# A change to a kernel

A Trainium2 kernel in raw Bass. Each change is traced through the code before it is run; then its result is given, and at the end why.

## The inputs

From the reference program:

~~~python
D_MODEL = 1024
BATCH = 1
SEQ = 128
DEPTH = 2
DEC_BATCH = 1
DEC_SEQ = 512
PAST_LEN = 128
GRID_W = 64
D_MIX = D_MODEL
D_ATTN = D_MIX // 2
D_CONV = D_MIX - D_ATTN
N_HEADS = 4
HEAD_DIM = D_ATTN // (2 * N_HEADS)
V_DIM = 2 * HEAD_DIM
CONV_W = 3
D_FF = 2816
ROPE_BASE = 10000.0
EPS = 1e-6
Q_BLOCK = 128
N_MOD = 6
D_IN = 3 * D_ATTN + 3 * D_CONV
SPLITS = (D_ATTN, 2 * D_ATTN, 3 * D_ATTN, 3 * D_ATTN + D_CONV, 3 * D_ATTN + 2 * D_CONV)
kernel_name = 'hybrid_diffattn_shortconv_dit_step'
_drawn_inputs = setup_inputs
def setup_inputs(seed: int = 0) -> dict:
    key = jax.random.key(seed)
    ks = jax.random.split(key, 24)
    f32 = jnp.float32
    nrm = lambda k, shape, s: jax.random.normal(k, shape, f32) * s
    return {
        'x_prompt': nrm(ks[0], (BATCH, SEQ, D_MODEL), 1.0),
        'x_sample': nrm(ks[1], (DEC_BATCH, DEC_SEQ, D_MODEL), 1.0),
        'cache_k': nrm(ks[2], (DEC_BATCH, DEPTH, PAST_LEN, N_HEADS, 2, HEAD_DIM), 1.0),
        'cache_v': nrm(ks[3], (DEC_BATCH, DEPTH, PAST_LEN, N_HEADS, V_DIM), 1.0),
        'c': nrm(ks[4], (DEC_BATCH, D_MODEL), 1.0),
        'c_ctx': nrm(ks[5], (D_MODEL,), 1.0),
        'w_mod': nrm(ks[6], (DEPTH, D_MODEL, N_MOD * D_MODEL), D_MODEL ** -0.5),
        'b_mod': nrm(ks[7], (DEPTH, N_MOD * D_MODEL), 0.02),
        'norm1_g': 1.0 + nrm(ks[8], (DEPTH, D_MODEL), 0.02),
        'w_in': nrm(ks[9], (DEPTH, D_MODEL, D_IN), D_MODEL ** -0.5),
        'q_norm_g': 1.0 + nrm(ks[10], (DEPTH, HEAD_DIM), 0.02),
        'k_norm_g': 1.0 + nrm(ks[11], (DEPTH, HEAD_DIM), 0.02),
        'lambda_q1': nrm(ks[12], (DEPTH, HEAD_DIM), 0.1),
        'lambda_k1': nrm(ks[13], (DEPTH, HEAD_DIM), 0.1),
        'lambda_q2': nrm(ks[14], (DEPTH, HEAD_DIM), 0.1),
        'lambda_k2': nrm(ks[15], (DEPTH, HEAD_DIM), 0.1),
        'subln_g': 1.0 + nrm(ks[16], (DEPTH, V_DIM), 0.02),
        'conv_w': nrm(ks[17], (DEPTH, CONV_W, D_CONV), CONV_W ** -0.5),
        'conv_norm_g': 1.0 + nrm(ks[18], (DEPTH, D_CONV), 0.02),
        'w_out': nrm(ks[19], (DEPTH, D_MIX, D_MODEL), D_MIX ** -0.5),
        'norm2_g': 1.0 + nrm(ks[20], (DEPTH, D_MODEL), 0.02),
        'w_up': nrm(ks[21], (DEPTH, D_MODEL, 2 * D_FF), D_MODEL ** -0.5),
        'ffn_conv_w': nrm(ks[22], (DEPTH, CONV_W, 2 * D_FF), CONV_W ** -0.5),
        'w_down': nrm(ks[23], (DEPTH, D_FF, D_MODEL), D_FF ** -0.5),
    }
def setup_inputs(seed=0):
    import zlib
    import numpy as np
    out = dict(_drawn_inputs(seed))
    spreads = {}
    factors = {'norm1_g': 2.932,
     'q_norm_g': 8.0,
     'lambda_q1': 3.171,
     'lambda_q2': 4.166,
     'lambda_k2': 5.615,
     'subln_g': 6.35,
     'conv_norm_g': 5.401,
     'norm2_g': 3.163}
    for name, (base, spread) in spreads.items():
        noise = np.random.default_rng([zlib.crc32(name.encode()), seed]).standard_normal(out[name].shape)
        drawn = base * np.exp(spread * noise) if base else spread * noise
        out[name] = __import__('jax').numpy.asarray(drawn.astype(out[name].dtype))
    for name, factor in factors.items():
        out[name] = (out[name] * factor).astype(out[name].dtype)
    return out
~~~

## The kernel

This version passes the check below. Parts that the changes do not touch are left out, as marked.

~~~python
import math
from contextlib import ExitStack
import concourse.bass as bass
import numpy as np
from concourse import mybir
F32 = mybir.dt.float32
F32R = mybir.dt.float32r
ALU = mybir.AluOpType
ACT = mybir.ActivationFunctionType
AX = mybir.AxisListType
ds = bass.ds
P = 128
D = 1024
KT = D // P
DEPTH = 2
SEQ, DEC, PAST = 128, 512, 128
NH, HD, VD = 4, 64, 128
D_ATTN = D_CONV = 512
FF = 2816
NMOD = 6
GRID_W = 64
EPS = 1e-6
SCALE = HD ** -0.5
T = 644
HALF = T // 2
C_PROMPT, C_SAMPLE = 1, 130
TOK_TILES = [C_PROMPT] + [C_SAMPLE + P * i for i in range(DEC // P)]
NT = len(TOK_TILES)
PIECES = [(C_PROMPT, SEQ, 0, C_PROMPT, 0), (C_SAMPLE, HALF - C_SAMPLE, 0, C_SAMPLE, 1),
          (HALF, C_SAMPLE + DEC - HALF, 1, 0, 1)]
TILE_CUTS = [(t, max(c0, h * HALF) - c0, min(c0 + P, (h + 1) * HALF) - max(c0, h * HALF), h, max(c0 - h * HALF, 0))
             for t, c0 in enumerate(TOK_TILES) for h in range(2) if max(c0, h * HALF) < min(c0 + P, (h + 1) * HALF)]
B_RMS = [(5, 6), (5, 6), (3, 4)]
B_SUM, C_SUM = 6, 400
N_KEY = PAST + DEC
TILE_SEQ = [0] + [1] * (DEC // P)
K_PROMPT, K_PAST, K_SAMPLE = 0, SEQ, SEQ + PAST
UC = 256
SLOT = KT * UC
QC, KH = 512, KT // 2
# ... lines 41 to 51 left out
BLK = KH * P
DW = 2 * P
MOD_PRE = 8
MOD_LAYER = 24
MOD_RING = MOD_LAYER - 8
# ... lines 57 to 63 stand in the diff
LAST = DEPTH - 1
GAP_A = [10] * LAST + [6]
def load_order(l):
    mod = [("mod", j) for j in range(MOD_LAYER)]
    split = [("split", n) for n in range(N_SPLIT)]
# ... lines 69 to 77 left out
ORDER = [load_order(l) for l in range(DEPTH)]
# ... lines 79 to 115 left out
V_BMOD, V_N1, V_N2, V_CONV, V_CNG, V_SUB, V_FFN = 0, 48, 56, 64, 76, 80, 128
# ... lines 117 to 119 left out
HALVES = 24
N_SMALL = 15
YT_BANKS = [6, 7, 0, 1, 3, 4, 2, 5, 6, 7]
YT_WAITS = {0: 4, 2: 6, 4: 7, NT: KT}
OT_BANKS = [2, 3, 4, 0, 1]
MOD_BANK = 7
# ... lines 126 to 136 stand in the diff
    return 2 if h == GAP_A[l] + 1 else MOD_BANK
LAM_INIT = [0.8 - 0.6 * math.exp(-0.3 * i) for i in range(DEPTH)]
def hybrid_step(nc, x_prompt, x_sample, cache_k, cache_v, c_sample, c_ctx, w_mod, b_mod, norm1_g, w_in, q_norm_g,
                k_norm_g, lambda_q1, lambda_k1, lambda_q2, lambda_k2, subln_g, conv_w, conv_norm_g, w_out,
                norm2_g, w_up, ffn_conv_w, w_down, ident_in, rope_in, y_prompt, y_sample, new_k, new_v):
    ctx = ExitStack()
    with ctx:
        def sb(name, shape, dt=F32, scope=None):
            return (scope or ctx).enter_context(nc.sbuf_tensor(name, shape, dt))
        def sem(name):
            return ctx.enter_context(nc.semaphore(name))
        x = sb("x", [P, KT, T])
        raw_all = sb("raw_all", [P, 9 * BLK])
        early = ExitStack()
        pre_w = sb("pre_w", [P, MOD_PRE // 2, SLOT], scope=early)
# ... lines 152 to 158 left out
        tmp = sb("tmp", [P, 2, T])
        ident = sb("ident", [P, P])
        ones = sb("ones", [P, P])
        junk = sb("junk", [P, VD])
        rope = sb("rope", [P, 2, 4, HD])
        vecs = sb("vecs", [P, DEPTH, V_N])
        modv = sb("modv", [P, NMOD, KT, 2])
        gain = sb("gain", [P, KT, 2])
        cT = sb("cT", [P, KT, QUAD])
        mod_row = sb("mod_row", [P, 2 * UC])
        qkg = sb("qkg", [P, 2, DEPTH, HD])
        neglam = sb("neglam", [P, DEPTH])
        lam_s = sb("lam_s", [P, 4])
# ... lines 172 to 180 left out
        brow = sb("brow", [1, 768], scope=early)
        lamb = sb("lamb", [P, 4, DEPTH, HD], scope=early)
        lamp = sb("lamp", [P, 2, DEPTH, HD], scope=early)
        xsq = sb("xsq", [P, NT, D], scope=early)
        early.close()
        mix = ExitStack()
        h_hi = sb("h_hi", [P, KT, T], F32R, scope=mix)
        h_lo = sb("h_lo", [P, KT, T], F32R, scope=mix)
        first = ExitStack()
        mod_q = sb("mod_q", [P, 4, SLOT], scope=first)
        first.close()
        aT = sb("aT", [P, N_KEY], scope=mix)
        rope_q = sb("rope_q", [P, 2, 2, 4, HD], scope=mix)
        qT = sb("qT", [P, NH, NT * P], scope=mix)
        kT = sb("kT", [P, NH, K_SAMPLE + DEC], scope=mix)
        v = sb("v", [P, 6, D_ATTN], scope=mix)
# ... lines 197 to 202 stand in the diff
        rt = sb("rt", [P, 2, D_ATTN], scope=prep)
        kc = sb("kc", [P, D_ATTN], scope=prep)
        prep.close()
        stage = ExitStack()
        xin = sb("xin", [P, NT, D], scope=stage)
        stage.close()
        att = ExitStack()
        probs = sb("probs", [P, 2, 2, N_KEY], scope=att)
        o = sb("o", [P, ROUNDS, VD], scope=att)
        att.close()
        mix.close()
        mlp = ExitStack()
        hc_hi = sb("hc_hi", [P, KH, 4, HALF], F32R, scope=mlp)
        hc_lo = sb("hc_lo", [P, KH, 4, HALF], F32R, scope=mlp)
        early_gap = ExitStack()
# ... lines 218 to 223 left out
        gap.close()
        ub = sb("ub", [P, 2, T], scope=mlp)
        cen = tmp
        gt = sb("gt", [P, T], scope=mlp)
# ... lines 228 to 230 left out
        ub_held = sb("ub_held", [P, 2, T], scope=mlp)
        plain = ExitStack()
        g_early = sb("g_early", [P, 2, 2, T], scope=plain)
        hfull = sb("hfull", [P, KT, T], scope=plain)
        plain.close()
        gg = sb("gg", [P, CHUNKS[0], 2, T], F32R, scope=mlp)
        mlp.close()
# ... lines 238 to 244 stand in the diff
        raw_f = raw_all[:, :]
        raw_b = raw_all[:, :].rearrange("p (b n) -> p b n", n=BLK)
        whi_f, wlo_f = (t[:, :, :].rearrange("p b n -> p (b n)") for t in (w_hi, w_lo))
        whi_b, wlo_b = (t.rearrange("p (b n) -> p b n", n=BLK) for t in (whi_f, wlo_f))
        hb_hi, hb_lo = (t[:, :, :, :].rearrange("p k s n -> p k (s n)") for t in (hc_hi, hc_lo))
        hfv = hfull[:, :, :].rearrange("p k (h n) -> p k h n", h=2)
        mf = modv[:, :, :, :].rearrange("p v t s -> p (v t s)")
        raw_full = [sem("raw_full0"), sem("raw_full1")]
        pre_full = [sem("pre_full%d" % u) for u in range(MOD_PRE)]
        hi_done = [sem("hi_done0"), sem("hi_done1")]
        split_full = [sem("split_full0"), sem("split_full1")]
        unit_done = [sem("unit_done0"), sem("unit_done1")]
        mod_used = sem("mod_used")
        row_read, modT_full, mod_ready = sem("row_read"), sem("modT_full"), sem("mod_ready")
# ... lines 259 to 262 left out
        const_ready, silu_c, setup_full, setup_read = (sem("const_ready"), sem("silu_c"), sem("setup_full"),
                                                       sem("setup_read"))
        lam_ready, lam_exp, cT_ready = sem("lam_ready"), sem("lam_exp"), sem("cT_ready")
        xT_full, xT_read = sem("xT_full"), sem("xT_read")
# ... lines 267 to 269 left out
        diag_ready, rb_full = sem("diag_ready"), sem("rb_full")
        tmp_ready, hh_ready, h_ready = sem("tmp_ready"), sem("hh_ready"), sem("h_ready")
        qkv_full, qkv_read, qsq_ready, qsum_ready, qrms_ready, qk_ready, qkT_full, qkT_read, v_ready = (
            sem(s) for s in ("qkv_full", "qkv_read", "qsq_ready", "qsum_ready", "qrms_ready", "qk_ready",
# ... lines 274 to 303 left out
        def usable(l, n):
            return l * SPLIT_SLOT + n // 2 + 2
# ... lines 306 to 316 left out
        def _(sp):
# ... lines 318 to 341 left out
            for l in range(DEPTH):
# ... lines 343 to 346 left out
                def split_unit(n):
                    if n < C_U + 6:
                        if n < C_U:
                            load(n % 2, w_in_v, l * KT + n % 2 * KH, KH, n // 2 * QC, QC)
                        else:
                            pair, kind = divmod(n - C_U, 3)
                            col = 3 * D_ATTN + D_CONV * (1, 2, 0)[kind] + pair * UC
# ... lines 354 to 449 left out
                def down_block(c, q):
# ... lines 451 to 459 left out
                    k0 = l * (FF // P) + CH0[c]
# ... lines 461 to 481 left out
        def _(pool):
# ... lines 483 to 486 left out
            for l in range(DEPTH):
# ... lines 488 to 493 left out
                pool.wait_ge(mod_used, MOD_LAYER * l + MOD_PRE + 4)
# ... lines 495 to 499 left out
                def add_block(dst, src, which):
                    pool.dma_start(raw_f[:, BLK * dst:BLK * (dst + 1)], raw_f[:, BLK * src:BLK * (src + 1)],
                                   accum_op=ALU.add).then_inc(sum_full[which], 16)
# ... lines 503 to 520 left out
            pool.wait_ge(out_done, 16 * DEPTH)
            pool.wait_ge(nk_out, 16 * DEPTH)
# ... lines 523 to 531 left out
        def _(pe):
            mm = nc.tensor.matmul
            def gemm(out, b, kt, width, col, mov_hi, mov_lo):
                wh = w_hi[:, b, 0:kt * width].rearrange("p (t n) -> p t n", n=width)
                wl = w_lo[:, b, 0:kt * width].rearrange("p (t n) -> p t n", n=width)
                for k in range(kt):
                    mm(out, wh[:, k, col:col + P], mov_hi(k), start=k == 0, stop=False)
                    mm(out, wh[:, k, col:col + P], mov_lo(k), start=False, stop=False)
                    ins = mm(out, wl[:, k, col:col + P], mov_hi(k), start=False, stop=k == kt - 1)
                return ins
            def mod_sum(l, h, u, b, landed_at):
                if b == "x" or b == "t":
                    pe.wait_ge(modx_full if b == "x" else modt_full, 32 * (l + 1))
                    wu = (mod_x if b == "x" else mod_t)[:, u, :].rearrange("p (t n) -> p t n", n=UC)
                    if b == "t" and u == 0:
                        pe.wait_ge(mod_ready, MOD_LAYER_G * l + h + MOD_PRE_G)
                elif b == "q":
                    pe.wait_ge(modq_full[2 * h + u], 16 * (l + 1))
                    wu = mod_q[:, 2 * h + u, :].rearrange("p (t n) -> p t n", n=UC)
# ... lines 551 to 557 stand in the diff
                else:
                    pe.wait_ge(raw_full[b], landed_at)
                    wu = raw[:, b, :].rearrange("p (t n) -> p t n", n=UC)
                    if u == 0:
                        pe.wait_ge(mod_ready, MOD_LAYER_G * l + h + MOD_PRE_G)
                for part in range(2):
                    for q in range(4):
                        k = 4 * part + q
                        ins = mm(ps[QUAD * q:QUAD * (q + 1), mod_bank(l, h), u * UC:(u + 1) * UC], cT[:, k, :],
                                 wu[:, k, :], start=part == 0, stop=part == 1)
                ins.then_inc(mod_used, 1)
            def mod_turn(l, h):
                if l is None:
                    pe.wait_ge(row_read, PRE_ORDER.index(h) + 1)
                else:
                    pe.wait_ge(row_read, MOD_LAYER_G * l + h + (MOD_PRE_G + 1))
                for t in range(4):
                    ins = nc.tensor.transpose(ps[:, mod_bank(l, h), t * P:(t + 1) * P],
                                              mod_row[:, t * P:(t + 1) * P], ident[:, :])
                ins.then_inc(modT_full, 1)
            def stat(l, which):
                pe.wait_ge(ssq_ready, 3 * l + (1 + which))
                for last, part in enumerate((ssq, sq)):
                    if last and which != 1:
                        pe.wait_ge(sq_ready, 16 * l + KT * (1 + which // 2))
                    for t in range(NT):
                        c0 = C_SUM + NT * last + t
# ... lines 585 to 587 left out
            def spread(l, which):
                for t, off, n, h, p0 in TILE_CUTS:
                    if off == 0:
                        pe.wait_ge(diag_ready, 3 * NT * l + (NT * which + t + 1))
                    ins = mm(ps[:, B_RMS[which][h], p0:p0 + n], ones[:, :], diag[:, t * P + off:t * P + off + n],
                             start=True, stop=True)
                    if off + n == P:
                        ins.then_inc(rb_full, 1)
            pe.sem_inc(unit_done[0], 1)
            pe.sem_inc(unit_done[1], 1)
            pe.sem_inc(stat_full, 1)
            def pre_sum(h):
                for u in range(2):
                    mod_sum(None, h, u, None, None)
# ... lines 602 to 612 left out
            nc.tensor.transpose(ps[:, 7, 0:P], crow[:, :], ident[:, :]).then_inc(setup_full, 1)
            pe.wait_ge(x_in, 32)
            for j in range(2):
                for t in range(4):
                    ins = nc.tensor.transpose(ps[:, j, t * P:(t + 1) * P],
# ... lines 618 to 624 stand in the diff
            pe.wait_ge(ffn_in, 64)
            pe.wait_ge(xT_read, 2 + KT)
            for l in range(DEPTH):
                for r in range(3):
                    ins = nc.tensor.transpose(ps[:, 2 + l, r * P:(r + 1) * P], vrow[:, l, r, :], ident[:, :])
                ins.then_inc(setup_full, 1)
# ... lines 631 to 658 stand in the diff
                        mod_turn(l, h - 1)
                    elif t % 2:
                        r = mod_raw(l, 2 * h + u)
                        mod_sum(l, h, u, r % 2, landed(l, r))
# ... lines 663 to 689 stand in the diff
                ins.then_inc(qkT_full, 1)
                for p in range(1, 3):
                    pe.wait_ge(split_full[0], l * SPLIT_SLOT + 2 + p)
                    for t in range(NT):
                        pe.wait_ge(qkv_read, 2 * NT * l + NT * p + (t + 1 - NT))
                        qkv_unit(0, t)
# ... lines 696 to 703 left out
                    pe.wait_ge(split_full[1], l * SPLIT_SLOT + 2 + p)
# ... lines 705 to 707 left out
                def conv_half(i):
                    n = C_U + i // 4
                    b, tile, h = n % 2, (i % 4) // 2, i % 2
                    if i % 4 == 0:
                        pe.wait_ge(split_full[b], usable(l, n))
# ... lines 713 to 721 left out
                    ins.then_inc(unit_done[b] if i % 4 == 3 else conv_full, 1)
                def qk_scores(i):
# ... lines 724 to 728 left out
                    for s in range(2):
                        if t == 0:
                            parts, k0 = [(0, SEQ)], K_PROMPT
                        else:
                            parts, k0 = ([(512, N_KEY), (0, 512)], [(384, N_KEY), (0, 384)])[s], K_PAST
# ... lines 734 to 784 left out
                def out_unit(n, b):
                    def chain(j, h, k0=0, k1=KT):
                        wh, wl = (half[:, b, :].rearrange("p (t n) -> p t n", n=UC)[:, :, j * P:(j + 1) * P]
# ... lines 788 to 849 left out
                def gate_tile(g, k):
                    wh, wl = (half[:, g, :].rearrange("p (s t n) -> p s t n", s=2, n=P) for half in (w_hi, w_lo))
# ... lines 852 to 871 left out
                def product(b, part, bank, first):
                    out = ps[:, bank, 0:HALF]
                    hh, hl, slot = (hc_hi, hc_lo, part) if part < T1 else (ht_hi, ht_lo, part - T1)
                    for k in range(KH):
                        c0 = BLK * b + P * k
# ... lines 877 to 921 left out
                def down(c, m, k0, k1):
                    kf, b = CHUNKS[c], m // 2 % 2
                    wh, wl = (half[:, b, 0:kf * DW].rearrange("p (t n) -> p t n", n=DW)[
# ... lines 925 to 961 left out
            for j in range(2 * NT):
                kh, t = divmod(j, NT)
                if j in YT_WAITS:
                    pe.wait_ge(x_ready, 16 * DEPTH + YT_WAITS[j])
# ... lines 966 to 972 left out
        def _(act):
            A = nc.scalar.activation
            def rows(l, h):
                if l is None:
                    n = PRE_ORDER.index(h)
                    act.wait_ge(mod_used, 2 * n + 2)
                    if n:
                        act.wait_ge(modT_full, n)
                else:
                    act.wait_ge(mod_used, MOD_LAYER * l + (MOD_PRE + 2 * h + 2))
                A(mod_row[:, :], ps[:, mod_bank(l, h), :], ACT.Copy).then_inc(row_read, 1)
# ... lines 984 to 1005 left out
            A(crow[:, :], crow[:, :], ACT.Silu).then_inc(silu_c, 1)
            act.sem_inc(sq_ready, KT)
            act.wait_ge(x_in, 32)
            for t in range(NT):
                ins = A(xsq[:, t, :], xin[:, t, :], ACT.Square, accum_out=rms5[:, t:t + 1])
            ins.then_inc(sum_ready, 1)
            def rms_of(l, which, scale):
                act.wait_ge(sum_ready, 3 * l + (1 + which))
                A(rms5[:, :], rms5[:, :], ACT.Sqrt, bias=eps[:, :], scale=scale).then_inc(rms_ready, 1)
            rms_of(0, 0, 1.0 / D)
            def split_hi_of(l, n, i=None, size=SLOT):
                b = n % 2
                act.wait_ge(raw_full[b], at(landed(l, raw_of(l, n)), i, 32))
                act.wait_ge(unit_done[b], at(l * SPLIT_SLOT + (n // 2 + 1), i))
                if l and n < 2:
                    act.wait_ge(dn_done, dm(l - 1, len(CHUNKS) - 1, 5 + 2 * n) + 1)
# ... lines 1022 to 1052 stand in the diff
                        dst = kT[:, :, K_PAST:K_PAST + P]
                    elif n <= NT:
                        dst = qT[:, :, (n - 1) * P:n * P]
                    else:
                        t = n - 1 - NT
                        c0 = K_PROMPT if t == 0 else K_SAMPLE + (t - 1) * P
                        dst = kT[:, :, c0:c0 + P]
                    act.wait_ge(qkT_full, 11 * l + (n + 1))
                    A(dst, ps[:, bank, :].rearrange("p (s n) -> p s n", n=P), ACT.Copy).then_inc(qkT_read, 1)
                def item(p, t):
                    if t < NT - 1:
                        act.wait_ge(qkv_full, 12 * l + (4 * p + t + 1))
                    else:
                        act.wait_ge(unit_done[1], done(l, 2 * p + 1))
                    n = NT * p + t
                    A(sq[:, 0:D_ATTN], ps[:, t, :], ACT.Square).then_inc(qsq_ready, 1)
                    if n >= 2:
                        act.wait_ge(qk_ready, 2 * NT * l + (n - 1))
                    A(qraw[:, n % 2, :], ps[:, t, :], ACT.Copy).then_inc(qkv_read, 1)
                    act.wait_ge(qsum_ready, 2 * NT * l + (n + 1))
                    A(st8[:, n % 2, :], st8[:, n % 2, :], ACT.Sqrt, bias=eps[:, :], scale=1.0 / HD
# ... lines 1074 to 1076 left out
                for p in range(3):
                    if p == 1:
                        qk_copy(0)
                    for t in range(NT):
                        if t == NT - 1 and p:
# ... lines 1082 to 1102 stand in the diff
                        else:
                            act.wait_ge(unit_done[1], done(l, 2 * p + 1))
                        A(v[:, t + (t > 0), :], ps[:, t, :], ACT.Copy).then_inc(v_ready, 1)
                for i in range(HALVES):
                    unit, tile, h = i // 4, (i % 4) // 2, i % 2
                    if i % 4 == 0 and unit:
                        split_hi(C_U + unit + 1)
                    if unit % 3 == 0:
                        if i == 12:
                            act.wait_ge(xb_read, 16 * l + 8)
                        if i % 4 == 3:
                            act.wait_ge(unit_done[unit % 2], done(l, C_U + unit))
                        else:
                            act.wait_ge(conv_full, 18 * l + (3 * unit + i % 4 + 1))
                        A(cgb[:, tile, h * HALF:(h + 1) * HALF], ps[:, h, 0:HALF], ACT.Copy).then_inc(cg_read, 1)
                    if 1 <= i < ROUNDS + 1:
                        w = P if (i - 1) % NT == 0 else N_KEY
                        act.wait_ge(aT_full, ROUNDS * l + i)
                        A(aT[:, 0:w], probsT[:, 0:w], ACT.Copy).then_inc(aT_ready, 1)
                    if i < ROUNDS:
# ... lines 1123 to 1127 left out
                        for s in range(2):
                            ins = A(probs[:, i % 2, s, 0:w], scores[:, s * N_KEY:s * N_KEY + w], ACT.Exp,
                                    bias=nbias[:, i % 2, s:s + 1], scale=SCALE,
                                    accum_out=sums[:, i % 2, s:s + 1])
                        ins.then_inc(exp_done, 1)
                    if 2 <= i < ROUNDS + 2:
# ... lines 1134 to 1138 left out
                        if r == ROUNDS - 1:
                            act.drain()
                            A(ssq_o[:, :], ssq_o[:, :], ACT.Sqrt, bias=eps[:, :], scale=1.0 / VD
                              ).then_inc(orms_ready, 1)
                for t in range(NT):
                    c0 = TOK_TILES[t]
# ... lines 1145 to 1150 left out
                for h in range(2):
                    for k in range(4):
                        act.wait_ge(tmp_ready, NORMED * l + (NORM1 + 4 * h + k + 1))
# ... lines 1154 to 1156 left out
                        ins.then_inc(hh_ready, 1)
# ... lines 1158 to 1172 left out
                def h_full(k):
                    act.wait_ge(xr_ready, KT * l + k + 1)
                    for c0, n, s in ((C_PROMPT, SEQ, 0), (C_SAMPLE, DEC, 1)):
                        ins = A(hfull[:, k, c0:c0 + n], hfull[:, k, c0:c0 + n], ACT.Identity,
                                bias=modv[:, 3, k, s:s + 1], scale=gain[:, k, s:s + 1])
# ... lines 1178 to 1344 left out
        def _(dve):
            V = nc.vector
            def mod_post(l, h):
                dve.wait_ge(modT_full, PRE_ORDER.index(h) + 1 if l is None else MOD_LAYER_G * l + (MOD_PRE_G + h + 1))
                vec = h // 2 if l is None else (h // 2 + 2) % NMOD
                c0 = vec * KT + 4 * (h % 2)
                if l is None:
                    bias = vecs[:, 0, V_BMOD + c0:V_BMOD + c0 + 4]
                elif h < 8:
                    bias = vecs[:, l, V_BMOD + c0:V_BMOD + c0 + 4]
                else:
                    bias = vecs[:, l + 1, V_BMOD + c0:V_BMOD + c0 + 4]
                half = modv[:, vec, 4 * (h % 2):4 * (h % 2) + 4, :]
                V.tensor_reduce(half, ps[:, mod_bank(l, h), :].rearrange("p (t q m) -> p t m q", q=4, m=QUAD)[
                    :, :, 0:2, :], axis=AX.X, op=ALU.add)
                dve.drain()
                V.tensor_tensor(half, half, bias.unsqueeze(2).broadcast_to([P, 4, 2]), ALU.add
                                ).then_inc(mod_ready, 1)
            V.memset(crow[:, :], 0.0)
            dve.drain()
# ... lines 1365 to 1369 left out
            dve.drain()
            dve.sem_inc(const_ready, 1)
            for b in range(2):
                dve.sem_inc(split_full[b], 1)
# ... lines 1374 to 1377 left out
            dve.wait_ge(setup_full, 1)
            V.tensor_copy(cT[:, :, 0:2].rearrange("p t s -> p s t"),
                          ps[:, 7, 0:2 * KT].rearrange("p (s t) -> p s t", s=2)).then_inc(setup_read, 1)
            dve.drain()
# ... lines 1382 to 1386 left out
            for k in range(KT):
                dve.wait_ge(xT_full, k + 3)
                V.tensor_copy(x[:, k, C_SAMPLE:C_SAMPLE + DEC], ps[:, (2 + k) % 5, :]).then_inc(xT_read, 1)
            def reciprocals_of(l, which):
                if l or which:
                    dve.wait_ge(stat_full, 3 * l + (1 + which))
                    V.tensor_reduce(rms5[:, :], ps[:, B_SUM, C_SUM:C_SUM + 2 * NT].rearrange(
                        "p (a t) -> p t a", a=2), axis=AX.X, op=ALU.add).then_inc(sum_ready, 1)
                dve.wait_ge(rms_ready, 3 * l + (1 + which))
                V.reciprocal(rms5[:, :], rms5[:, :])
                dve.drain()
                for t in range(NT):
                    V.tensor_scalar(diag[:, t * P:(t + 1) * P], ident[:, :], rms5[:, t:t + 1], None, ALU.mult
                                    ).then_inc(diag_ready, 1)
            reciprocals_of(0, 0)
            def split_lo_of(l, n, i=None, size=SLOT):
                b = n % 2
                dve.wait_ge(hi_done[b], at(l * SPLIT_SLOT + (n // 2 + 1), i))
                V.tensor_tensor(w_lo[:, b, 0:size], raw[:, b, 0:size], w_hi[:, b, 0:size].bitcast(F32),
                                ALU.subtract).then_inc(split_full[b], 1)
            for l in range(DEPTH):
                dve.wait_ge(setup_full, 2 + l)
                V.tensor_copy(vecs[:, l, :], ps[:, 2 + l, 0:V_N]).then_inc(setup_read, 1)
            dve.wait_ge(setup_full, 4)
            V.tensor_copy(qkg[:, :, :, :].rearrange("p a l n -> p (a l n)"), ps[:, 4, 0:256]
                          ).then_inc(setup_read, 1)
            V.tensor_copy(lamb[:, :, :, :].rearrange("p a l n -> p (a l n)"), ps[:, 7, :]).then_inc(setup_read, 1)
            dve.drain()
            mod_post(None, 0)
            split_lo_of(0, 0)
# ... lines 1417 to 1428 stand in the diff
                    split_lo_of(l, n, i, size)
                def gains(vec, gain_col, k0=0, k1=KT):
                    V.scalar_tensor_tensor(out=gain[:, k0:k1, :], in0=modv[:, vec + 1, k0:k1, :], scalar=1.0,
                                           in1=vecs[:, l, gain_col + k0:gain_col + k1].unsqueeze(2).broadcast_to(
# ... lines 1433 to 1465 stand in the diff
                        V.memset(buf[:, :, a:e].bitcast(F32), 0.0)
                dve.drain()
                if l:
                    gains(0, V_N1)
# ... lines 1470 to 1502 stand in the diff
                    dve.wait_ge(qsq_ready, 2 * NT * l + (n + 1))
                    V.tensor_reduce(st8[:, n % 2, :], groups(sq[:, 0:D_ATTN]), axis=AX.X, op=ALU.add
                                    ).then_inc(qsum_ready, 1)
                for p in range(3):
                    if p:
                        split_lo(2 * p + 2)
                        mod_post(l, 2 * p)
# ... lines 1510 to 1521 stand in the diff
                        dve.wait_ge(qrms_ready, 2 * NT * l + (n + 1))
                        V.reciprocal(st8[:, n % 2, :], st8[:, n % 2, :])
                        dve.drain()
                        V.tensor_tensor(groups(q), groups(q),
                                        st8[:, n % 2, :].unsqueeze(2).broadcast_to([P, 8, HD]), ALU.mult)
                        dve.drain()
                        if t < NT - 1:
                            group_sums(n + 1)
                        if t == 0:
                            V.tensor_tensor(groups(qn[:, 0, :]), groups(q),
                                            qkg[:, p, l, :].unsqueeze(1).broadcast_to([P, 8, HD]), ALU.mult
                                            ).then_inc(qk_ready, 1)
                            continue
                        V.tensor_tensor(groups(rt[:, 0, :]), groups(q),
                                        rope_q[:, p, 0, t - 1, :].unsqueeze(1).broadcast_to([P, 8, HD]), ALU.mult)
                        for m in range(2):
                            def member(ap, m):
                                return ap.rearrange("p (a m n) -> p a m n", m=2, n=16)[:, :, m, :]
# ... lines 1540 to 1542 left out
                        dve.drain()
                        V.tensor_tensor(qn[:, t, :], rt[:, 0, :], rt[:, 1, :], ALU.add).then_inc(qk_ready, 1)
# ... lines 1545 to 1547 left out
                for i in range(HALVES):
                    unit, tile, h = i // 4, (i % 4) // 2, i % 2
                    pair, kind = divmod(unit, 3)
                    if 1 <= i < ROUNDS + 1:
# ... lines 1552 to 1555 left out
                        dve.drain()
                        V.tensor_tensor(rec[:, r, 1:2], rec[:, r, 1:2], neglam[:, l:l + 1], ALU.mult)
                        V.tensor_scalar(probs[:, r, 0, 0:w], probs[:, r, 0, 0:w], rec[:, r, 0:1], None, ALU.mult)
                        dve.drain()
                        V.scalar_tensor_tensor(out=probs[:, r, 0, 0:w], in0=probs[:, r, 1, 0:w],
                                               scalar=rec[:, r, 1:2], in1=probs[:, r, 0, 0:w], op0=ALU.mult,
                                               op1=ALU.add).then_inc(a_ready, 1)
                    if i == ROUNDS + 2:
                        dve.wait_ge(orms_ready, l + 1)
                        V.reciprocal(ssq_o[:, :], ssq_o[:, :])
                        dve.drain()
                        V.tensor_tensor(o[:, :, :], o[:, :, :],
                                        ssq_o[:, :].unsqueeze(2).broadcast_to([P, ROUNDS, VD]),
                                        ALU.mult).then_inc(on_ready, 1)
                    if kind:
                        if i % 4 == 3:
                            dve.wait_ge(unit_done[unit % 2], done(l, C_U + unit))
# ... lines 1573 to 1576 left out
                    if kind == 1:
                        dve.wait_ge(cg_read, 8 * l + (4 * pair + i % 4 + 1))
                        V.tensor_tensor(z[:, cols], ps[:, h, 0:HALF], z[:, cols], ALU.mult).then_inc(xb_read, 1)
# ... lines 1580 to 1617 left out
                for t in range(NT):
                    c0 = TOK_TILES[t]
# ... lines 1620 to 1854 left out
def _tables():
    half = HD // 2
# ... lines 1857 to 1862 left out
    both = np.stack([np.cos(ang), np.sin(ang) * sign]).astype(np.float32)
# ... lines 1864 to 1885 left out
~~~

## The check

Each version is built for the chip and then run in the instruction-level simulator with its race detector on. The run must end, and the outputs must be finite and agree with the reference within bounds. A version can fail by a data race, a semaphore race, a deadlock, NaN or inf, wrong values, a read of memory that it has not written, or a refusal by the build. The simulator fills memory that was never written with NaN and refuses most reads of bytes that still belong to an earlier tile.

## Change 1, to the kernel above

~~~diff
--- before.py
+++ after.py
@@ -57,7 +57,7 @@
 RAW_SLOT = (N_SPLIT + MOD_RING) // 2
 RAW_PRE = 0
 MOD_PRE_G, MOD_LAYER_G = MOD_PRE // 2, MOD_LAYER // 2
-NORM1, MIXN = NT * KT, 2 * 4
+NORM1, MIXN = 2 * KT, 2 * 4
 NORMED = NORM1 + MIXN
 LAG = 3
 QUAD = 32
@@ -126,11 +126,6 @@
 PRE_ORDER = [0, 2, 1, 3]
 PRE_BANKS = {0: 0, 2: 1, 1: 7, 3: 7}
 PRE_SLOT = {0: 0, 1: 2, 4: 1, 5: 3, 2: 4, 3: 5, 6: 6, 7: 7}
-def norm_order(l):
-    if l == 0:
-        return [(t, 4 * half + k) for half in range(2) for t in range(NT) for k in range(4)]
-    return [(t, k) for t in range(NT) for k in range(KT)]
-NORM_ORDER = [norm_order(l) for l in range(DEPTH)]
 def mod_bank(l, h):
     if l is None:
         return PRE_BANKS[h]
@@ -197,6 +192,9 @@
         cgb = sb("cgb", [P, 2, T], scope=mix)
         tap = tmp
         y = sb("y", [P, 4, T], scope=mix)
+        norm = ExitStack()
+        hn = sb("hn", [P, 4, T], scope=norm)
+        norm.close()
         prep = ExitStack()
         qraw = sb("qraw", [P, 2, D_ATTN], scope=prep)
         qn = sb("qn", [P, NT, D_ATTN], scope=prep)
@@ -238,7 +236,6 @@
         ps = ctx.enter_context(nc.psum_tensor("ps", [P, 8, 512], F32))
         scores = ps[:, 2:5, :].rearrange("p b n -> p (b n)")
         probsT = ps[:, 5:7, :].rearrange("p b n -> p (b n)")
-        tmp_t = tmp[:, :, :].rearrange("p a n -> p (a n)")[:, 0:KT * P].rearrange("p (k n) -> p k n", n=P)
         tmp_h = tmp[:, :, :].rearrange("p a (b n) -> p (a b) n", n=HALF)
         xf = x[:, :, :].rearrange("p t n -> p (t n)")
         raw = raw_all[:, 0:2 * SLOT].rearrange("p (b n) -> p b n", b=2)
@@ -551,7 +548,9 @@
                     if u == 0:
                         pe.wait_ge(mod_ready, MOD_LAYER_G * l + h + MOD_PRE_G)
                 elif l is None:
-                    if h == 3 and u == 0:
+                    if h == 1 and u == 0:
+                        pe.wait_ge(setup_read, 5)
+                    elif h == 3 and u == 0:
                         pe.wait_ge(mod_ready, 3)
                     pe.wait_ge(pre_full[2 * h + u], 32)
                     wu = pre_unit(2 * h + u).rearrange("p (t n) -> p t n", n=UC)
@@ -618,7 +617,6 @@
                                               xin[:, 0, (4 * j + t) * P:(4 * j + t + 1) * P], ident[:, :])
                 ins.then_inc(xT_full, 1)
             x_sample(range(0, KT))
-            spread(0, 0)
             pe.wait_ge(cT_ready, 1)
             pre_sum(0)
             pe.wait_ge(small_in, 16 * N_SMALL)
@@ -631,28 +629,30 @@
             mm(ps[:, 4, 0:256], ones[0:1, :], brow[0:1, 512:768], start=True, stop=True)
             mm(ps[:, 7, :], ones[0:1, :], brow[0:1, 0:512], start=True, stop=True).then_inc(setup_full, 1)
             mod_turn(None, 0)
+            spread(0, 0)
             pre_sum(2)
             mod_turn(None, 2)
+            pre_sum(1)
             for l in range(DEPTH):
                 if l:
                     stat(l, 0)
                     spread(l, 0)
-                def qkv_unit(b, t, follow=False):
-                    col = TOK_TILES[t]
+                def qkv_step(b, t, i):
+                    col, k = TOK_TILES[t], b * KH + i
                     wh = w_hi[:, b, :].rearrange("p (t n) -> p t n", n=QC)
                     wl = w_lo[:, b, :].rearrange("p (t n) -> p t n", n=QC)
-                    out = ps[:, t, :]
+                    mm(ps[:, t, :], h_hi[:, k, col:col + P], wh[:, i, :], start=k == 0, stop=False)
+                    mm(ps[:, t, :], h_hi[:, k, col:col + P], wl[:, i, :], start=False, stop=False)
+                    return mm(ps[:, t, :], h_lo[:, k, col:col + P], wh[:, i, :], start=False, stop=k == KT - 1)
+                def qkv_unit(b, t):
                     for i in range(KH):
-                        k = b * KH + i
-                        if follow:
-                            pe.wait_ge(h_ready, NORM1 * l + NORM_ORDER[l].index((t, k)) + 1)
-                        mm(out, h_hi[:, k, col:col + P], wh[:, i, :], start=k == 0, stop=False)
-                        mm(out, h_hi[:, k, col:col + P], wl[:, i, :], start=False, stop=False)
-                        ins = mm(out, h_lo[:, k, col:col + P], wh[:, i, :], start=False, stop=k == KT - 1)
+                        ins = qkv_step(b, t, i)
                     if t == NT - 1:
                         ins.then_inc(unit_done[b], 1)
                     elif b:
                         ins.then_inc(qkv_full, 1)
+                def normed(k, t):
+                    pe.wait_ge(h_ready, NORM1 * l + 2 * k + (2 if t else 1))
                 def pair_steps(h, b, t):
                     u = t // 2
                     if t == 0:
@@ -663,27 +663,35 @@
                 def first_pair_sum(h):
                     for u in range(2):
                         mod_sum(l, h, u, "q", None)
-                def beside_first(b, t):
-                    if l == 0:
-                        if (b, t) in ((0, 0), (0, 2)):
-                            pre_sum(1 + t)
-                        elif (b, t) in ((0, 1), (0, 3)):
-                            mod_turn(None, t)
-                    if (b, t) == ((1, 0) if l else (1, 1)):
+                pe.wait_ge(split_full[0], usable(l, 0))
+                for k in range(KH):
+                    for t in range(NT):
+                        normed(k, t)
+                        ins = qkv_step(0, t, k)
+                    if k == KH - 1:
+                        ins.then_inc(unit_done[0], 1)
+                    if l == 0 and k == 1:
+                        pre_sum(3)
+                    elif l == 0 and k < 3:
+                        mod_turn(None, 1 + k)
+                    elif l and k == 1:
                         first_pair_sum(0)
-                    elif (b, t) == ((0, 2) if l else (1, 2)):
+                    elif l and k == 3:
                         mod_turn(l, 0)
-                    elif (b, t) == ((0, 3) if l else (1, 3)):
-                        first_pair_sum(1)
+                pe.wait_ge(split_full[1], usable(l, 1))
+                for k in range(KH, KT):
+                    for t in range(3):
+                        normed(k, t)
+                        ins = qkv_step(1, t, k - KH)
+                        if k == KT - 1:
+                            ins.then_inc(qkv_full, 1)
                 if l == 0:
-                    first_units = [(b, t) for b in range(2) for t in range(NT)]
-                else:
-                    first_units = [(0, 0), (1, 0), (0, 1), (1, 1), (0, 2), (0, 3), (0, 4), (1, 2), (1, 3), (1, 4)]
-                for b, t in first_units:
-                    if t == 0:
-                        pe.wait_ge(split_full[b], usable(l, b))
-                    qkv_unit(b, t, follow=True)
-                    beside_first(b, t)
+                    first_pair_sum(0)
+                qkv_unit(1, 3)
+                if l == 0:
+                    mod_turn(l, 0)
+                qkv_unit(1, 4)
+                first_pair_sum(1)
                 pe.wait_ge(kv_in, 16 * l + 16)
                 for s in range(4):
                     ins = nc.tensor.transpose(ps[:, 5, s * P:(s + 1) * P], kc[:, s * P:(s + 1) * P], ident[:, :])
@@ -1022,31 +1030,33 @@
                 A(w_hi[:, b, 0:size], raw[:, b, 0:size], ACT.Copy).then_inc(hi_done[b], 1)
             rows(None, 0)
             split_hi_of(0, 0)
-            act.wait_ge(lam_ready, 1)
-            A(lam_s[:, :], lam_s[:, :], ACT.Exp).then_inc(lam_exp, 1)
             rows(None, 2)
             for l in range(DEPTH):
                 def split_hi(n, i=None, size=SLOT):
                     split_hi_of(l, n, i, size)
                 def rms(which, scale):
                     rms_of(l, which, scale)
-                def norm_hi(i):
-                    t, k = NORM_ORDER[l][i]
-                    act.wait_ge(tmp_ready, NORMED * l + (i + 1))
-                    A(h_hi[:, k, TOK_TILES[t]:TOK_TILES[t] + P], tmp_t[:, i % KT, :], ACT.Identity,
-                      bias=modv[:, 0, k, TILE_SEQ[t]:TILE_SEQ[t] + 1]).then_inc(hh_ready, 1)
+                def norm_hi(k):
+                    for s, (c0, n) in enumerate(((C_PROMPT, SEQ), (C_SAMPLE, DEC))):
+                        act.wait_ge(tmp_ready, NORMED * l + 2 * k + s + 1)
+                        A(h_hi[:, k, c0:c0 + n], hn[:, k % 4, c0:c0 + n], ACT.Identity,
+                          bias=modv[:, 0, k, s:s + 1]).then_inc(hh_ready, 1)
                 if l:
                     rms(0, 1.0 / D)
                     split_hi(1)
-                for i in range(NORM1):
-                    if l == 0 and i == NORM1 // 2:
+                for k in range(KT):
+                    norm_hi(k)
+                    if l == 0 and k == 0:
+                        rows(None, 1)
+                    elif l == 0 and k == 3:
                         act.wait_ge(mod_used, 4)
                         split_hi(1)
-                    norm_hi(i)
-                    if l == 0 and i in (11, 19):
-                        rows(None, 1 if i == 11 else 3)
-                    if l and i == 27:
+                        rows(None, 3)
+                        act.wait_ge(lam_ready, 1)
+                        A(lam_s[:, :], lam_s[:, :], ACT.Exp).then_inc(lam_exp, 1)
+                    elif l and k == 5:
                         rows(l, 0)
+                split_hi(2)
                 def qk_copy(n):
                     bank = 5 if n == 0 else 5 + (n - 1) % NT % 2
                     if n == 0:
@@ -1082,21 +1092,19 @@
                             rows(l, 2 * p)
                         if p:
                             qk_copy(1 + (p - 1) * NT + t)
-                    split_hi(2 * p + 2)
-                    if p == 0:
-                        if l == 0:
-                            rows(l, 0)
-                        else:
-                            rows(l, 1)
+                    if p:
+                        split_hi(2 * p + 2)
+                    elif l == 0:
+                        rows(l, 0)
                     for t in range(2 if p == 0 else 0, NT):
                         if t == NT - 1 and p:
                             rows(l, 2 * p + 1)
-                        if t == min(3 + p, NT - 1):
+                        if t == NT - 1 and p == 0:
+                            rows(l, 1)
+                        if t == NT - 1:
                             split_hi(2 * p + 3)
                         if p < 2:
                             item(p, t)
-                            if l == 0 and p == 0 and t == 3:
-                                rows(l, 1)
                             continue
                         if t < NT - 1:
                             act.wait_ge(qkv_full, 12 * l + (4 * p + t + 1))
@@ -1417,12 +1425,6 @@
             for l in range(DEPTH):
                 V.tensor_scalar(vecs[:, l, V_SUB:V_SUB + 1], vecs[:, l, V_SUB:V_SUB + 1], 1.0 - LAM_INIT[l], None,
                                 ALU.mult)
-            lv = lamb[:, :, :, :].rearrange("p (a c) l n -> p a c (l n)", c=2)
-            V.tensor_tensor(lamp[:, :, :, :].rearrange("p a l n -> p a (l n)"), lv[:, :, 0, :], lv[:, :, 1, :],
-                            ALU.mult)
-            dve.drain()
-            V.tensor_reduce(lam_s[:, :], lamp[:, :, :, :].rearrange("p a l n -> p (a l) n"), axis=AX.X, op=ALU.add
-                            ).then_inc(lam_ready, 1)
             mod_post(None, 2)
             for l in range(DEPTH):
                 def split_lo(n, i=None, size=SLOT):
@@ -1433,33 +1435,26 @@
                                                [P, k1 - k0, 2]), op0=ALU.add, op1=ALU.mult)
                 def reciprocals(which):
                     reciprocals_of(l, which)
-                def norm_items(i0, i1, beside):
-                    def segments(t):
-                        return [(TOK_TILES[t] + off, n, off, h, p0) for tile, off, n, h, p0 in TILE_CUTS if tile == t]
-                    for i in range(i0, i1 + LAG):
-                        if i < i1:
-                            t, k = NORM_ORDER[l][i]
-                            dve.wait_ge(rb_full, 3 * NT * l + (2 if t < 2 else 4) + 1)
-                            if i >= KT:
-                                dve.wait_ge(h_ready, NORM1 * l + (i - KT + 1))
-                            for c, m, p0, h, ph in segments(t):
+                def norm_tiles(k0, k1):
+                    dve.wait_ge(rb_full, 3 * NT * l + NT)
+                    for i in range(k0, k1 + 2):
+                        if i < k1:
+                            if i >= 4:
+                                dve.wait_ge(h_ready, NORM1 * l + 2 * (i - 3))
+                            for c0, n, h, p0, s in PIECES:
                                 ins = V.scalar_tensor_tensor(
-                                    out=tmp_t[:, i % KT, p0:p0 + m], in0=x[:, k, c:c + m],
-                                    scalar=gain[:, k, TILE_SEQ[t]:TILE_SEQ[t] + 1],
-                                    in1=ps[:, B_RMS[0][h], ph:ph + m], op0=ALU.mult, op1=ALU.mult)
-                            ins.then_inc(tmp_ready, 1)
-                        if i >= i0 + LAG:
-                            j = i - LAG
-                            t, k = NORM_ORDER[l][j]
-                            dve.wait_ge(hh_ready, NORMED * l + (j + 1))
-                            for c, m, p0, h, ph in segments(t):
-                                ins = V.scalar_tensor_tensor(
-                                    out=h_lo[:, k, c:c + m], in0=tmp_t[:, j % KT, p0:p0 + m],
-                                    scalar=modv[:, 0, k, TILE_SEQ[t]:TILE_SEQ[t] + 1],
-                                    in1=h_hi[:, k, c:c + m].bitcast(F32), op0=ALU.add, op1=ALU.subtract)
-                            ins.then_inc(h_ready, 1)
-                            if j in beside:
-                                beside[j]()
+                                    out=hn[:, i % 4, c0:c0 + n], in0=x[:, i, c0:c0 + n], scalar=gain[:, i, s:s + 1],
+                                    in1=ps[:, B_RMS[0][h], p0:p0 + n], op0=ALU.mult, op1=ALU.mult)
+                                if c0 != C_SAMPLE:
+                                    ins.then_inc(tmp_ready, 1)
+                        if i >= k0 + 2:
+                            k = i - 2
+                            for s, (c0, n) in enumerate(((C_PROMPT, SEQ), (C_SAMPLE, DEC))):
+                                dve.wait_ge(hh_ready, NORMED * l + 2 * k + s + 1)
+                                V.scalar_tensor_tensor(
+                                    out=h_lo[:, k, c0:c0 + n], in0=hn[:, k % 4, c0:c0 + n],
+                                    scalar=modv[:, 0, k, s:s + 1], in1=h_hi[:, k, c0:c0 + n].bitcast(F32),
+                                    op0=ALU.add, op1=ALU.subtract).then_inc(h_ready, 1)
                     dve.drain()
                 for buf in (h_hi, h_lo):
                     for a, e in ((0, 1), (C_SAMPLE - 1, C_SAMPLE), (T - 2, T)):
@@ -1470,33 +1465,43 @@
                     dve.drain()
                     reciprocals(0)
                     split_lo(1)
-                    norm_items(0, NORM1, {27: lambda: mod_post(l, 0)})
+                    norm_tiles(0, KT)
+                    mod_post(l, 0)
                 else:
                     gains(0, V_N1, 0, 4)
                     dve.drain()
-                    norm_items(0, NORM1 // 2, {15: lambda: mod_post(None, 1)})
+                    norm_tiles(0, 4)
+                    lv = lamb[:, :, :, :].rearrange("p (a c) l n -> p a c (l n)", c=2)
+                    V.tensor_tensor(lamp[:, :, :, :].rearrange("p a l n -> p a (l n)"), lv[:, :, 0, :], lv[:, :, 1, :],
+                                    ALU.mult)
+                    dve.drain()
+                    V.tensor_reduce(lam_s[:, :], lamp[:, :, :, :].rearrange("p a l n -> p (a l) n"), axis=AX.X,
+                                    op=ALU.add).then_inc(lam_ready, 1)
+                    mod_post(None, 1)
+                    split_lo(1)
+                    mod_post(None, 3)
+                    dve.drain()
+                    gains(0, V_N1, 4, KT)
+                    dve.drain()
+                    norm_tiles(4, KT)
                     dve.wait_ge(lam_exp, 1)
                     V.tensor_tensor(neglam[:, :], lam_s[:, DEPTH:2 * DEPTH], lam_s[:, 0:DEPTH], ALU.subtract)
                     dve.drain()
                     for j in range(DEPTH):
                         V.tensor_scalar(neglam[:, j:j + 1], neglam[:, j:j + 1], -LAM_INIT[j], None, ALU.add)
-                    split_lo(1)
-                    mod_post(None, 3)
-                    dve.drain()
-                    gains(0, V_N1, 4, KT)
-                    dve.drain()
-                    norm_items(NORM1 // 2, NORM1, {})
-                dve.wait_ge(mod_used, MOD_LAYER * l + MOD_PRE + 1)
-                for a in range(2):
-                    g4 = qkg[:, a, l, :].unsqueeze(1).broadcast_to([P, 4, HD])
-                    V.tensor_tensor(rope_q[:, a, 0, :, :], rope[:, 0, :, :], g4, ALU.mult)
-                    for m in range(2):
-                        def member(ap, m):
-                            return ap.rearrange("p (a m n) -> p a m n", m=2, n=16)[:, :, m, :]
-                        V.tensor_tensor(member(rope_q[:, a, 1, :, :].rearrange("p t n -> p (t n)"), m),
-                                        member(rope[:, 1, :, :].rearrange("p t n -> p (t n)"), m),
-                                        g4.rearrange("p t (a m n) -> p t a m n", m=2, n=16)[:, :, :, 1 - m, :],
-                                        ALU.mult)
+                split_lo(2)
+                def rope_tables():
+                    dve.wait_ge(mod_used, MOD_LAYER * l + MOD_PRE + 1)
+                    for a in range(2):
+                        g4 = qkg[:, a, l, :].unsqueeze(1).broadcast_to([P, 4, HD])
+                        V.tensor_tensor(rope_q[:, a, 0, :, :], rope[:, 0, :, :], g4, ALU.mult)
+                        for m in range(2):
+                            def member(ap, m):
+                                return ap.rearrange("p (a m n) -> p a m n", m=2, n=16)[:, :, m, :]
+                            V.tensor_tensor(member(rope_q[:, a, 1, :, :].rearrange("p t n -> p (t n)"), m),
+                                            member(rope[:, 1, :, :].rearrange("p t n -> p (t n)"), m),
+                                            g4.rearrange("p t (a m n) -> p t a m n", m=2, n=16)[:, :, :, 1 - m, :],
+                                            ALU.mult)
                 def groups(ap):
                     return ap.rearrange("p (g n) -> p g n", n=HD)
                 def group_sums(n):
@@ -1510,12 +1515,12 @@
                     for t in range(NT if p < 2 else 0):
                         n = NT * p + t
                         if t == 1 and p == 0:
-                            split_lo(2)
-                            if l == 0:
-                                mod_post(l, 0)
-                        if t == 3 + p:
+                            rope_tables()
+                        if t == 2 and p == 0 and l == 0:
+                            mod_post(l, 0)
+                        if t == NT - 1:
+                            split_lo(2 * p + 3)
                             mod_post(l, 2 * p + 1)
-                            split_lo(2 * p + 3)
                         q = qraw[:, n % 2, :]
                         if t == 0:
                             group_sums(n)
~~~

### Trace

1. The diff, hunk by hunk.
- `NORM1` becomes 16 (was 40); `NORMED` becomes 24. `norm_order` and `NORM_ORDER` go.
- New SBUF tile `hn` [P,4,T], in a scope closed before `prep`; `tmp_t` goes.
- PE: `pre_sum(1)` waits `setup_read` 5 and moves ahead of the layer loop. `spread(0, 0)` moves after `mod_turn(None, 0)`.
- PE: the first qkv pair runs k-outer, except tiles 3 and 4 of its second unit (banks 0-4, `h_ready`, `qkv_full`, `unit_done`), with `pre_sum(3)` and most of the turns between k steps.
- ACT: `norm_hi` works per k and per sequence from `hn`. `rows`, `split_hi` and the lambda `Exp` move.
- DVE: the `lamb`/`lamp` product moves from before `mod_post(None, 2)` to after `norm_tiles(0, 4)`. `norm_items` becomes `norm_tiles`; `rope_tables` and the splits move.

2. Counts of the norm. `PIECES` has three entries; `if c0 != C_SAMPLE` increments `tmp_ready` after the prompt piece and after the piece at HALF, so twice per k. ACT waits 2k+s+1: 1 and 2 for k=0, 9 and 10 for k=4, 15 and 16 for k=7. `hh_ready` and `h_ready` also gain 2 per k. `normed(k, t)` asks for 2k+1 at t=0 and 2k+2 otherwise. Layer 1 starts at 24 for `tmp_ready`/`hh_ready` and 16 for `h_ready`. The counts agree.

3. Is `hn` overwritten too soon? Slot i%4 is rewritten by DVE at i=4. Its ACT readers at k=0 finished before `hh_ready` 2, which DVE waited for in k=0's subtraction. The DVE reader of the slot posted `h_ready` 2, and `dve.wait_ge(h_ready, NORM1 * l + 2 * (i - 3))` waits for that value. This closes.

4. Who else owns the bytes of `hn`? It is 4*644*4 = 10304 bytes and, among others, shares its start with `qraw` (4096), which `qn` (10240) follows, and with `xin` (20480). `xin` was read by PE transposes and by ACT's `Square`. DVE reaches `norm_tiles` after `rms_ready` 1, which follows `sum_ready` from that Square, and after all `xT_full`. `kc` begins at 4096+10240+4096 = 18432, past `hn`. ACT's first `qraw` write follows `qkv_full`, which follows all `h_ready`. It closes for these.

5. Layer 0 cross-engine order. PE: `pre_sum(1)` waits `setup_read` 5 (1+2+1+1 increments), so bank 7 is free of the `lamb` copy. After k=0 `mod_turn(None, 1)` waits `row_read` 3, given by ACT `rows(None, 1)` after `norm_hi(0)`. After k=1 `pre_sum(3)` waits `mod_ready` 3, given by `mod_post(None, 1)`, which needs only k=0..3 of the norm and that turn. After k=2 `mod_turn(None, 3)` waits `row_read` 4. ACT issues that row after `norm_hi(3)`, with `mod_used` 8 from `pre_sum(3)`. DVE's `split_lo(1)` needs ACT's `split_hi(1)`, which has `mod_used` 4 long before. No cycle appears.

6. Banks 0 and 1. PE's first qkv write to them follows `h_ready`, and DVE posts that after `mod_post(None, 0)` and `mod_post(None, 2)` read them. `spread(0, 0)` writes banks 5 and 6 only. PSUM order closes.

7. The moved lambda block. Are the bytes of `lamb` still there? `brow`, `lamb`, `lamp` and `xsq` are allocated with `scope=early`, then `early.close()`, and the next allocation is `h_hi` in `mix`. On a stack `h_hi` therefore starts at or before `brow`. If it starts at `brow`: `brow` takes bytes 0-3072, `lamb` 4*2*64*4 = 2048 bytes, 3072-5120, and `lamp` 1024 bytes, 5120-6144. `h_hi` has 2576 bytes per k, so k=0..3 cover 0-10304. Other early tensors may sit among the left-out lines just before `brow`. Up to 4160 bytes of them would still leave `lamb` and `lamp` wholly under k=0..3.

8. Order of the accesses. Before the change the product and `tensor_reduce` ran ahead of the layer loop, before any `h_hi` write. Now `norm_tiles(0, 4)` runs first. Inside it DVE waits `hh_ready` up to 8, so ACT's `A(h_hi[:, k, c0:c0 + n], ...)` for k=0..3 has landed. Then `lv[:, :, 0, :]` and `lv[:, :, 1, :]` read those bytes. They hold normalised activations, not the lambda vectors. The waits order ACT's writes ahead of the read, so the read itself is an ordered one of the wrong contents.

9. What follows in numbers? Each `lam_s` entry becomes a sum of 64 products of two activations of one channel. `norm1_g` is scaled by 2.932, so an activation is near 2.9(1+s) in size plus a shift of order one half. A sum has a spread near 8*2.93^2 = 69, times (1+s)^2, with a positive mean from the shift. There are 128 partitions times 4 sums. fp32 `exp` overflows above about 88, so many of the 512 arguments overflow. ACT's `Exp` of `lam_s` gives inf, and `neglam` becomes inf or NaN. It enters `rec[:, r, 1:2]` and then the attention of every head.

10. The `lamp` write also lands in `h_hi`. Is it ordered against PE? PE reads k=2 and k=3 only after `pre_sum(3)` has waited for `mod_ready` 3, which DVE posts after the block. Those reads are ordered and take corrupted values. PE's k=1 reads are ordered by nothing against the block. If `h_hi` starts exactly at `brow`, `lamp` begins at float 1280, column 636 of k=1, and tile 4 reads columns up to 641. That would be a six-column race. If `crow` or `vrow` lies in `early` ahead of `brow`, `lamp` moves into k=2 or k=3 and the race is gone. Those allocation lines are left out.

11. Remaining places. `rope_tables` still waits `mod_used` 9, raised by `first_pair_sum(0)` ahead of `qkv_unit(1, 3)`; DVE calls it at t=1, so PE does not depend on it. `split_hi(2)` waits `unit_done[0]`, posted at k=3. The three `qkv_full` increments at k=7, one at t=3, and `unit_done[1]` at t=4 match ACT's waits.

12. Weighing. The semaphores and the new `hn` tile hold. The fault is the lambda product, read after `h_hi` has taken over `lamb`'s bytes. It is certain on every schedule for any layout in which `h_hi` for k=0..3 covers `lamb`. The overflow of `Exp` to inf is the expected first sign. A data race through `lamp` on the last columns of k=1, or a refusal over bytes owned by another tile, is the alternative, depending on the exact offsets.

Verdict before the run: it produces NaN or inf (chance of passing: 5 in 100).

### Result

The version failed with a data race.

~~~text
PsumBankConflict: PSUM bank conflict (core 0): DVE READ(ps) and the earlier PE WRITE(ps) both use PSUM bank 0, partitions 0-31, and nothing orders them: the earlier instruction is PE instruction #42 and engine DVE is only synchronized with PE instructions through #25.
Prior Instruction I-1490 :  PE Matmult wait:S[pre_full0]>=32 out=[dt.float32@ps_set:[[4096, 32], [1, 256]]] in=[dt.float32@pre_w_set:[[8192, 128], [1, 256]], dt.float32@cT_set:[[256, 128], [1, 32]]] start_tensor_calc=True stop_tensor_calc=False tile_size=(128, 32) tile_position=(0, 0) 
Current Instruction I-15155 : DVE TensorCopy wait:S[xT_full]>=6 out=[dt.float32@x_set+2062:[[5152, 128], [1, 512]]] in=[dt.float32@ps_set:[[4096, 128], [1, 512]]]  update:S[xT_read]++1
~~~

## Trying a fix

DVE's `xT_full` 6 read is the k=3 `x_sample` copy from bank (2+3)%5 = 0. PE #42, waiting `pre_full0` 32, is `pre_sum(0)` writing bank 0. The old `spread(0, 0)` waited for `diag_ready`, which DVE posts after every `x` copy; moving it below `mod_turn(None, 0)` removed that order, and `cT_ready` does not supply it. `xT_read` ends at 2 + KT, so the k=3 copy posts 6. Waiting for 6 before `pre_sum(0)` suffices and keeps the new place of `spread`; bank 1 is covered by the later wait for 10. The same slip, a move past an order that guarded reused storage, is in the lambda product: steps 7 and 8 hold, so `lamb` likely lies under `h_hi`. It must be read before the layer loop.

~~~diff
--- before.py
+++ after.py
@@ -619,4 +619,5 @@
             x_sample(range(0, KT))
             pe.wait_ge(cT_ready, 1)
+            pe.wait_ge(xT_read, 6)
             pre_sum(0)
             pe.wait_ge(small_in, 16 * N_SMALL)
@@ -1426,4 +1427,10 @@
                 V.tensor_scalar(vecs[:, l, V_SUB:V_SUB + 1], vecs[:, l, V_SUB:V_SUB + 1], 1.0 - LAM_INIT[l], None,
                                 ALU.mult)
+            lv = lamb[:, :, :, :].rearrange("p (a c) l n -> p a c (l n)", c=2)
+            V.tensor_tensor(lamp[:, :, :, :].rearrange("p a l n -> p a (l n)"), lv[:, :, 0, :], lv[:, :, 1, :],
+                            ALU.mult)
+            dve.drain()
+            V.tensor_reduce(lam_s[:, :], lamp[:, :, :, :].rearrange("p a l n -> p (a l) n"), axis=AX.X, op=ALU.add
+                            ).then_inc(lam_ready, 1)
             mod_post(None, 2)
             for l in range(DEPTH):
@@ -1472,10 +1479,4 @@
                     dve.drain()
                     norm_tiles(0, 4)
-                    lv = lamb[:, :, :, :].rearrange("p (a c) l n -> p a c (l n)", c=2)
-                    V.tensor_tensor(lamp[:, :, :, :].rearrange("p a l n -> p a (l n)"), lv[:, :, 0, :], lv[:, :, 1, :],
-                                    ALU.mult)
-                    dve.drain()
-                    V.tensor_reduce(lam_s[:, :], lamp[:, :, :, :].rearrange("p a l n -> p (a l) n"), axis=AX.X,
-                                    op=ALU.add).then_inc(lam_ready, 1)
                     mod_post(None, 1)
                     split_lo(1)
~~~

The k=3 copy needs only `xT_full` 6, raised by transposes already issued, so the new wait cannot close a cycle and orders bank 0. The count of 6 rests on two prompt increments in left-out lines, confirmed by 2 + KT. The lambda product again precedes all `h_hi` writes, and the later `Exp` still finds `lam_ready` 1. The remaining risk is a further hidden conflict, such as the bytes under `hn` or the reordered first pair. Chance of passing: 66 in 100.

The patched version passed the check.

The run confirms the patched version as a whole, on the simulator and not on a chip. The wait cures the bank conflict and still lets `pre_sum(0)` run beside the x copies after k=3. Moving the lambda product back gives up a part of the change; no run tested it alone, and its need rests on left-out allocations. "It must be read before the layer loop" is too strong: in layer 0, ahead of the `h_hi` memsets, would also do.

## Why change 1 failed

The deciding rule is the message's, and the Trainium skill's PSUM page agrees: a TensorE write and a VectorE read in one bank and quadrant must be ordered. Before the change the `diag_ready` wait inside `spread(0, 0)` protected the pending x copies. On a chip an overlap raises `PSUM_COLLISION` and can spoil the read, and even without overlap the x tile can be overwritten before its copy.

The trace in hindsight. Step 6 went wrong. It is right that `spread(0, 0)` writes only banks 5 and 6, but its "PSUM order closes" is false: for banks 0 and 1 it checked only the qkv writes. Step 1 recorded the move of `spread(0, 0)`, but no step asked which wait moved with it or what `pre_sum(0)` now overtakes. The printed code shows it: x copies use banks 2, 3, 4, 0, 1, 2, 3, 4, and `PRE_BANKS` gives bank 0.

Step 12's "The semaphores and the new `hn` tile hold" is therefore false about the ordering as a whole.

Step 4 also has a small slip: the first `qkv_full` does not follow all `h_ready`. At k=7, t=0 `normed` asks for 15 of the 16. No harm comes of it, since the one subtraction left reads slot 3 of `hn`, from byte 7728, and `qraw` ends at byte 4096.

The lambda fault of steps 7 to 9 is a separate matter. No run shows it: the check of the failing version stopped earlier, and the patched version has the block before `mod_post(None, 2)` again. The NaN or inf forecast for it stays untested. Had it been right, the bank conflict comes earlier in the program and would still be met first.

To carry over. When a block holding a semaphore wait is moved later on an engine's queue, list the PSUM banks and SBUF bytes that the instructions it no longer precedes use, and check that another wait orders each conflicting access by another engine.
